# A change to a kernel

A Trainium2 kernel in raw Bass. Each change is traced through the code before it is run; then its result is given, and at the end why.

## The inputs

From the reference program:

~~~python
D_MODEL = 1024
BATCH = 1
SEQ = 1024
DEPTH = 1
DEC_BATCH = 8
DEC_SEQ = 1
PAST_LEN = 2048
PAGE_SIZE = 128
N_HEADS = 8
N_KV_HEADS = 2
GQA = N_HEADS // N_KV_HEADS
HEAD_DIM = 64
NSA_WIDTH = N_HEADS * HEAD_DIM
KV_WIDTH = 2 * N_KV_HEADS * HEAD_DIM
N_GATES = 3 * N_HEADS
CMP_LEN = 32
CMP_STRIDE = 16
CMP_RATIO = CMP_LEN // CMP_STRIDE
SEL_BLOCK = 64
N_SELECT = 16
WINDOW = 512
Q_BLOCK = 128
SSM_WIDTH = D_MODEL - NSA_WIDTH
SSM_GROUP = 16
SSM_GROUPS = SSM_WIDTH // SSM_GROUP
SSM_STATE = 64
MIX_WIDTH = NSA_WIDTH + SSM_WIDTH
IN_WIDTH = NSA_WIDTH + 3 * KV_WIDTH + N_GATES + SSM_WIDTH
D_FF = (D_MODEL * 11 // 4 + 127) // 128 * 128
CONV_W = 3
EPS = 1e-6
NEG = -1e30
BIG = 1e30
kernel_name = 'nsa_s5_hybrid_convffn_step'
~~~

The reference program's inputs, by name, type and shape:

~~~text
x_prompt: float32 [1, 1024, 1024]
x_sample: float32 [8, 1, 1024]
cache_kv_cmp: float32 [1, 160, 128, 2, 2, 64]
cache_kv_sel: float32 [1, 160, 128, 2, 2, 64]
cache_kv_win: float32 [1, 8, 512, 2, 2, 64]
state_ssm_re: float32 [1, 8, 32, 64]
state_ssm_im: float32 [1, 8, 32, 64]
state_ffn_conv: float32 [1, 8, 2, 5632]
page_table: int32 [8, 16]
norm_mix: float32 [1, 1024]
w_in: float32 [1, 1024, 1816]
pe_cmp: float32 [1, 2, 32, 64]
w_cmp: float32 [1, 2, 32, 64, 64]
ssm_a_re: float32 [1, 32, 64]
ssm_a_im: float32 [1, 32, 64]
ssm_log_dt: float32 [1, 32]
ssm_b_re: float32 [1, 32, 64, 16]
ssm_b_im: float32 [1, 32, 64, 16]
ssm_c_re: float32 [1, 32, 16, 64]
ssm_c_im: float32 [1, 32, 16, 64]
ssm_d: float32 [1, 512]
w_glu: float32 [1, 512, 1024]
b_glu: float32 [1, 1024]
w_out: float32 [1, 1024, 1024]
norm_ffn: float32 [1, 1024]
w_up: float32 [1, 1024, 5632]
conv_w: float32 [1, 3, 5632]
conv_b: float32 [1, 5632]
w_down: float32 [1, 2816, 1024]
norm_final: float32 [1024]
~~~

## The kernel

This version passes the check below. Parts that the changes do not touch are left out, as marked.

~~~python
import concourse.bass as bass
from concourse import mybir
F32 = mybir.dt.float32
F32R = mybir.dt.float32r
BF16 = mybir.dt.bfloat16
I32 = mybir.dt.int32
U32 = mybir.dt.uint32
ALU = mybir.AluOpType
ACT = mybir.ActivationFunctionType
AX = mybir.AxisListType
P = 128
D_MODEL = 1024
SEQ = 1024
NB = 8
TOK = SEQ + NB
TG = TOK // 3
KD = D_MODEL // P
NT = SEQ // P
NH, NKV, HD = 8, 2, 64
GQA = NH // NKV
NSAW = NH * HD
KVW = 2 * NKV * HD
NGATE = 3 * NH
SSMW = D_MODEL - NSAW
CUT_KV = NSAW
CUT_U = NSAW + 3 * KVW + NGATE
# ... lines 27 to 33 left out
WIN = 512
G, PS, GC = 32, 64, 16
NJ = G // 2
CH = 8
NCH = SEQ // CH
DFF = 2816
NF = DFF // P
SCALE = HD ** -0.5
EPS = 1e-6
# ... lines 43 to 50 left out
def plan(nc, k):
    def at(name, shape, dtype, offset):
        size = 4 if dtype in (F32, F32R, I32, U32) else 2
        for d in shape[1:]:
            size *= d
        assert BASE + offset + size <= nc.sbuf_usable_end, (name, offset, size)
        return nc.alloc_sbuf_tensor_at(name, shape, dtype, offset=BASE + offset), (offset + size + 31) // 32 * 32
    BASE = 16512
    k.at = at
    k.ident, o = at("ident", [P, P], F32, 0)
    k.ones, o = at("ones", [P, P], F32, o)
    k.identb, o = at("identb", [P, P], BF16, o)
    k.mask_new, o = at("mask_new", [P, P], BF16, o)
    k.mask_old, o = at("mask_old", [P, P], BF16, o)
    k.mask_cmp, o = at("mask_cmp", [P, NT, 64], BF16, o)
    k.seen_cmp, o = at("seen_cmp", [P, 64], F32, o)
# ... lines 67 to 72 stand in the diff
    k.xT, o = at("xT", [P, KD, TOK], F32, 9216)
    k.off_mix = o
    k.mixT, o = at("mixT", [P, KD, TOK], F32, o)
    k.off_u = o
# ... lines 77 to 81 left out
    k.kv, o = at("kv", [P, NT + 1, KVG], F32, o)
    k.off_tmp = o
def stage_load(nc, k):
    at = k.at
    k.xtok, o = at("xtok", [P, NT, D_MODEL], F32, k.off_q)
# ... lines 87 to 92 stand in the diff
    xt_ready = nc.alloc_semaphore("xt_ready")
# ... lines 94 to 99 stand in the diff
            xv = k.dram["x_prompt"][0].rearrange("(t p) d -> p t d", p=P)
            for n in range(2):
                sp.dma_start(k.xtok[:, 4 * n:4 * n + 4], xv[:, 4 * n:4 * n + 4]).then_inc(x_loaded[n], 16)
            sp.dma_start(k.xs[:], k.dram["x_sample"].rearrange("b s d -> (b s) d")).then_inc(x_loaded[1], 16)
        @block.gpsimd
        def _(pool):
            pool.memset(k.ident[:], 0.0).then_inc(const_made, 1)
# ... lines 107 to 121 left out
            pool.affine_select(out=k.seen_cmp[:], in_=k.ones[:, 0:64], compare_op=ALU.is_ge, fill=0.0,
                               base=-31, pattern=[[-SUB, 64]], channel_multiplier=1).then_inc(const_made, 1)
        @block.scalar
        def _(act):
            for n, v in enumerate((k.dram["norm_mix"][0], k.dram["norm_ffn"][0], k.dram["norm_final"], k.dram["b_glu"][0])):
                act.dma_start(k.vrow[8 * n:8 * n + 8], v.rearrange("(a p) -> a p", p=P)).then_inc(vec_loaded, 16)
# ... lines 128 to 137 stand in the diff
        @block.tensor
        def _(pe):
            pe.wait_ge(const_made, 3)
            for t in range(NT):
                if t % 4 == 0:
                    pe.wait_ge(x_loaded[t // 4], 16 if t == 0 else 32)
# ... lines 144 to 153 left out
            mm.then_inc(xt_ready, 1)
            pe.wait_ge(vec_loaded, 8 * 16)
            pe.wait_ge(xt_dve, 5)
            pe.transpose(k.ps[:, 1, 0:32], k.vrow[:], k.ident[0:32, 0:32])
            for n in range(4):
                mm = pe.transpose(k.ps[:, 1, 32 + 2 * NF * n:32 + 2 * NF * (n + 1)], k.crow[:, n],
                                  k.ident[0:2 * NF, 0:2 * NF])
# ... lines 161 to 209 stand in the diff
    k.w_qu, o = at("w_qu", [P, KD, NSAW], F32, o)
# ... lines 211 to 217 stand in the diff
    rows_out = nc.alloc_semaphore("rows_out")
    cmp_out = nc.alloc_semaphore("cmp_out")
    k.cmp_rows_stored = (cmp_out, 16 * NT)
    k.stores.append(k.cmp_rows_stored)
    n_rows_out = [0]
# ... lines 223 to 235 stand in the diff
            outs = [k.dram["p_kv_cmp"], k.dram["p_kv_sel"], k.dram["p_kv_win"]]
            for t in range(NT):
                sp.wait_ge(left_act, NQ + t + 1)
# ... lines 239 to 246 left out
            for n, out in enumerate((k.dram["s_kv_cmp"], k.dram["s_kv_sel"], None)):
                dst = k.dram["s_kv_win"][0, :, WIN - 1] if out is None else out[0, :, 0]
                rows_to(dst.rearrange("b a h d -> b (a h d)"), k.kv[0:NB, NT, n * KVW:(n + 1) * KVW])
            rows_to(k.dram["s_kv_win"][0, :, 0:WIN - 1].rearrange("b t a h d -> b t (a h d)"),
# ... lines 251 to 265 stand in the diff
                                           hT[:, a, c * TG:c * TG + TG], **on)
                    elif kind == "kv":
                        n = P if t < NT else NB
# ... lines 269 to 277 left out
        def leave(eng, copy, half, left):
            for j, (kind, t) in enumerate(JOBS):
# ... lines 280 to 287 left out
                else:
                    s = slice(half * SSMW // 2, (half + 1) * SSMW // 2)
                    src = k.ps[0:(P if t < CH else NB), bank + half, 0:256]
                    if t < CH:
                        ins = copy(k.U[:, half * G // 2:(half + 1) * G // 2, CH - 1 - t, :],
                                   src.rearrange("p (g c) -> p g c", c=GC))
                    else:
                        ins = copy(k.us[:, s], src)
# ... lines 296 to 304 stand in the diff
    def __init__(self, nc, eng, name):
        self.eng, self.sem, self.count = eng, nc.alloc_semaphore(name), 0
    def __call__(self, ins):
# ... lines 308 to 310 left out
def stage_compress(nc, k):
    at = k.at
    k.tile, _ = at("tile", [P, 2, SUB, 2 * NKV, HD], F32, k.off_mix)
# ... lines 314 to 339 left out
    with nc.Block() as block:
        @block.sync
        def _(sp):
            wv = k.dram["w_cmp"][0]
# ... lines 344 to 360 left out
        def _(pool):
            pool.iota(k.lane[:], pattern=[[0, 1]], base=0, channel_multiplier=1).then_inc(lane_made, 1)
            pool.wait_ge(rows_known, 1)
            rows = k.dram["cache_kv_cmp"][0].rearrange("n (r s) x h d -> (n r) (s x h d)", s=SUB)
            for b in range(NB):
                j = b + 1
                if j >= 2:
                    pool.wait_ge(transposed, FILLS * (j - 1))
                pool.indirect_dma_start(k.tile[:, j % 2].rearrange("n s c d -> n (s c d)"), None, rows,
                                        bass.IndirectOffsetOnAxis(ap=k.rows_of[:, b:b + 1], axis=0)
                                        ).then_inc(tile_in[j % 2], 16)
        @block.tensor
        def _(pe):
# ... lines 374 to 380 left out
            def multiply(j, f, n):
                x, quad = f // 4, f % 4
                for h in range(NKV):
                    for a in range(2):
                        mm = pe.matmul(k.ps[:, 4 + 2 * (j % 2) + h, x * P:x * P + n],
                                       k.w_c[:, x, 2 * quad + a].rearrange("p r e -> p (r e)"),
                                       k.rowsT[:, f % 4, h, a, 0:n], start=(quad == 0 and a == 0), stop=(quad == 3 and a == 1))
                mm.then_inc(multiplied, 1)
# ... lines 389 to 422 left out
        def _(act):
            def shift(j, n):
                act.wait_ge(multiplied, FILLS * (j + 1))
                if j >= 2:
                    act.wait_ge(combined, j - 1)
                act.activation(k.late[:, j % 2, :, :, 0:n],
                               k.ps[HD:P, 4 + 2 * (j % 2):6 + 2 * (j % 2), 0:2 * P].rearrange("p h (x n) -> p h x n", x=2)[:, :, :, 0:n],
                               ACT.Copy).then_inc(shifted, 1)
            move(act, lambda o, i: act.activation(o, i, ACT.Copy), 0, moved_act, shift)
# ... lines 432 to 459 left out
def stage_prompt_compressed(nc, k):
    at = k.at
    k.oacc, _ = at("oacc", [P, NT, NSAW], F32, k.off_mix + 4 * TOK * 4)
# ... lines 463 to 470 left out
    powered = nc.alloc_semaphore("pc_powered")
    weighed = nc.alloc_semaphore("pc_weighed")
    turned = nc.alloc_semaphore("pc_turned")
    turned_out = nc.alloc_semaphore("pc_turned_out")
    valued = nc.alloc_semaphore("pc_valued")
    kept = nc.alloc_semaphore("pc_kept")
    gated = nc.alloc_semaphore("gated")
    v_turned = nc.alloc_semaphore("pc_v_turned")
    with nc.Block() as block:
        @block.tensor
        def _(pe):
# ... lines 482 to 494 left out
            def values(i):
# ... lines 496 to 507 left out
                for h in range(NH):
                    half = slice(64 * (h % 2), 64 * (h % 2) + 64)
# ... lines 510 to 518 left out
        def _(act):
            def keep(i):
                bank = 4 + 2 * (i % 2)
                act.activation(k.oacc[:, i].rearrange("p (a b d) -> p a b d", a=4, b=2),
                               k.ps[:, bank:bank + 2, 0:4 * HD].rearrange("p b (a d) -> p a b d", a=4),
                               ACT.Copy).then_inc(kept, 1)
# ... lines 525 to 574 left out
def stage_attend(nc, k):
    at = k.at
    k.kT, _ = at("kT", [P, 2, NKV, SEQ], F32R, k.off_mix)
    k.topT, _ = at("topT", [P, 2, 2 * GQA, P], F32R, k.off_q)
# ... lines 579 to 583 left out
    k.k_up, _ = at("k_up", [P, 4, 4 * P], F32R, o - 8192)
# ... lines 585 to 600 left out
    powered = nc.alloc_semaphore("a_powered")
    valued = nc.alloc_semaphore("a_valued")
    weighed = nc.alloc_semaphore("a_weighed")
    added = nc.alloc_semaphore("a_added")
# ... lines 605 to 646 left out
    with nc.Block() as block:
        @block.sync
        def _(sp):
            for b in range(NB):
                for h in range(NH):
                    r = NH * (b % (NB // 2)) + h
                    sp.dma_start(k.grow[r:r + 1, b // (NB // 2), :], k.gates[b:b + 1, NT, 3 * h:3 * h + 3]).then_inc(grow_in, 16)
            sp.wait_ge(grow_in, 16 * NB * NH)
# ... lines 655 to 723 left out
        def _(act):
# ... lines 725 to 731 left out
            def upper(g):
                if g >= 2:
                    act.wait_ge(scored, scores_to(g - 2, 1))
                for half in range(2):
                    act.activation(k.q_up[HD * half:HD * half + HD, g % 2], q_of(g), ACT.Copy).then_inc(q_upper, 1)
# ... lines 737 to 739 left out
            for n, (g, br, b) in enumerate(SCORES):
# ... lines 741 to 746 left out
                act.activation(probs[br][:, b - first].rearrange("p h q -> p (h q)"), k.ps[:, 4 + n % 2, :], ACT.Exp,
                               scale=SCALE).then_inc(powered, 1)
        @block.gpsimd
        def _(pool):
            for g in range(len(GROUPS)):
                pool.wait_ge(q_upper, 2 * g + 2)
                if g >= 2:
                    pool.wait_ge(scored, scores_to(g - 2, 1))
                pool.tensor_tensor(k.q_rest[HD:P, g % 2], q_of(g), k.q_up[0:HD, g % 2].bitcast(F32), ALU.subtract
                                   ).then_inc(rest_high, 1)
# ... lines 757 to 823 left out
def stage_turn_attention(nc, k):
    turned = nc.alloc_semaphore("t_turned")
    kept_act = nc.alloc_semaphore("t_kept_act")
    kept_dve = nc.alloc_semaphore("t_kept_dve")
    with nc.Block() as block:
        @block.tensor
        def _(pe):
            for i in range(NT):
                for a in range(4):
                    mm = pe.transpose(k.ps[:, i, a * P:a * P + P], k.oacc[:, i, a * P:a * P + P], k.ident[:])
                mm.then_inc(turned, 1)
        @block.scalar
        def _(act):
            for i in range(0, NT, 2):
                act.wait_ge(turned, i + 1)
                act.activation(k.mixT[:, 0:4, i * P:i * P + P], k.ps[:, i, :].rearrange("p (a q) -> p a q", a=4), ACT.Copy)
        @block.vector
        def _(dve):
            for i in range(1, NT, 2):
                dve.wait_ge(turned, i + 1)
                dve.tensor_copy(k.mixT[:, 0:4, i * P:i * P + P], k.ps[:, i, :].rearrange("p (a q) -> p a q", a=4))
class Steps:
    def __init__(self, nc, name, steps):
        self.sem, self.steps, self.base = nc.alloc_semaphore(name), steps, 0
# ... lines 848 to 857 left out
    at = k.at
# ... lines 859 to 885 left out
        def _(pe):
            for br in range(2):
                mm = pe.transpose(k.ps[:, 0, br * NB:br * NB + NB], k.kv[0:NB, NT, KVW * (1 + br):KVW * (1 + br) + P],
                                  k.ident[0:NB, 0:NB])
            mm.then_inc(kn_turned, 1)
        @block.vector
        def _(dve):
            dve.memset(k.qsm[:], 0.0).then_inc(zeroed, 1)
            dve.wait_ge(zeroed, 1)
            for kvh in range(NKV):
                hs = slice(kvh * GQA, (kvh + 1) * GQA)
                dve.tensor_copy(k.qsm[HD * kvh:HD * kvh + HD, :, hs], k.qT[:, hs, SEQ:TOK].rearrange("d h b -> d b h"))
            dve.wait_ge(kn_turned, 1)
            dve.tensor_copy(k.knT[:].rearrange("p a b -> p (a b)"), k.ps[:, 0, 0:2 * NB])
def stage_sample_attention(nc, k):
    at = k.at
# ... lines 902 to 915 left out
    k.sbuf, _ = at("sbuf", [R, PAST + 32], F32, k.off_mix + 4 * TOK * 4)
    k.keyT, _ = at("keyT", [P, 4, 4, P], F32, k.off_mix + 4 * TOK * 4 + (PAST + 32) * 4)
# ... lines 918 to 922 left out
    w_in = nc.alloc_semaphore("s_win_in")
    turned = nc.alloc_semaphore("s_turned")
# ... lines 925 to 938 left out
        def _(sp):
            for n in range(2):
                if n:
                    sp.wait_ge(vt, n)
                sp.dma_start(k.wrows[:].rearrange("p b s c -> p b (s c)"),
                             k.dram["cache_kv_win"][0, NH2 * n:NH2 * n + NH2].rearrange("b (p s) x h d -> p b (s x h d)", p=P)
                             ).then_inc(w_in, 16)
# ... lines 946 to 948 left out
            def gather(b):
                if b >= 2:
                    pool.wait_ge(turned, FILLS * (b - 1))
                pool.indirect_dma_start(tiles[b % 2][:].rearrange("p s c -> p (s c)"), None, rows,
                                        bass.IndirectOffsetOnAxis(ap=k.rows_of[:, b:b + 1], axis=0)
                                        ).then_inc(t_in[b % 2], 16)
# ... lines 955 to 1154 left out
def cmul(link, dve, out, a, b, tmp, conj=False):
# ... lines 1156 to 1162 left out
    at = k.at
# ... lines 1164 to 1169 left out
    k.H, _ = at("H", [P, 2, NJ, NCH + 1], F32, k.off_z)
    k.Bw, _ = at("Bw", [P, 2, NJ, CH, GC], F32, k.off_z)
    k.H_end, o = at("H_end", [P, 2], F32, k.off_z + 2 * NJ * (NCH + 1) * 4)
    k.KK, _ = at("KK", [GC, G, P], F32, k.off_u)
# ... lines 1174 to 1176 left out
    k.E, _ = at("E", [P, 2, NJ, NCH], F32, k.off_mix + 4 * TOK * 4)
# ... lines 1178 to 1186 left out
    k.Bin, _ = at("Bin", [P, 2, NJ, GC], F32, k.off_tt + 2 * NJ * NCH * 4)
    k.dd, _ = at("dd", [GC, G, GC], F32, k.off_q)
    k.PA, o = at("PA", [NJ, 20, P], F32, k.off_tt)
def stage_ssm_parameters(nc, k):
    at = k.at
    k.Cin, _ = at("Cin", [GC, 2, G, PS], F32, k.off_mix + 4 * TOK * 4)
# ... lines 1193 to 1203 left out
    k.hrow, _ = at("hrow", [P, 2, P], F32, k.off_z + 2 * NJ * NCH * 4 - 1024)
    k.dcol, _ = at("dcol", [GC, G], F32, k.off_ssm_end)
    k.ldt, _ = at("ldt", [NJ, 2], F32, k.off_ssm_end + 128)
    DT, X, MAG, TH, COS, SIN, ABR, ABI, FR, FI, DEN, ZR, T0, T1, T2, ARE, AIM = range(17)
    k.pt, _ = at("pt", [P, 2, NJ], F32, k.off_ssm_end + 256)
    SHORT = (ABR, ABI, FR, FI, MAG, COS, SIN)
    with nc.Block() as block:
# ... lines 1211 to 1262 left out
        def _(pool):
# ... lines 1264 to 1267 left out
            tmp = [k.TZ[:, 16 * n:16 * n + 16].rearrange("p g q -> p (g q)")[:, 0:NJ * PS].rearrange("p (j c) -> p j c", c=PS) for n in range(2)]
# ... lines 1269 to 1280 left out
        def _(dve):
# ... lines 1282 to 1330 left out
            for m in (1, 2, 4):
                a = [k.pw[:, n, 1:m + 1] for n in range(2)]
                b = [bc(k.pw[:, n, m], 1, m) for n in range(2)]
                tmp = [k.tt[:, n].rearrange("p j c -> p (j c)")[:, 1024:1024 + m * NJ].rearrange("p (a j) -> p a j", j=NJ) for n in range(2)]
# ... lines 1335 to 1347 left out
            tmp = [k.tt[:, n].rearrange("p j c -> p (j c)")[:, 1024:1024 + NJ * GC].rearrange("p (j c) -> p j c", c=GC) for n in range(2)]
# ... lines 1349 to 1364 left out
def stage_ssm_states(nc, k):
# ... lines 1366 to 1375 left out
    at = k.at
    k.ends, _ = at("ends", [P, 3, 2, P], F32, k.off_tt)
# ... lines 1378 to 1381 left out
    with nc.Block() as block:
        @block.sync
        def _(sp):
            sp.wait_ge(kk_kept, 5)
            for s in range(CH):
                sp.dma_start(k.TZ[GC * s:GC * s + GC, :, (CH - 1 - s) * GC:], k.KK[:, :, 0:(s + 1) * GC]).then_inc(tz_in, 16)
            sp.wait_ge(tz_in, 16 * CH)
        @block.tensor
        def _(pe):
# ... lines 1391 to 1414 left out
            for x in range(4):
                if x >= 2:
                    pe.wait_ge(kk_kept, x - 1)
                for a in range(4):
                    for g2 in range(2):
                        half = slice(PS * g2, PS * g2 + PS)
# ... lines 1421 to 1431 left out
        def _(pool):
            pool.tensor_copy(k.decay[:], bc(k.PB[:, 4], 2, NCH)).then_inc(decayed, 1)
            pool.wait_ge(decayed, 1)
            pool.memset(k.decay[:, :, 0:1], 0.0).then_inc(decayed, 1)
# ... lines 1436 to 1458 left out
        def _(dve):
            link = Link(nc, dve, "st_link")
            E = [k.E[:, n] for n in range(2)]
            tmp = [k.tt[:, n] for n in range(2)]
# ... lines 1463 to 1494 left out
def stage_ssm_outputs(nc, k):
    at = k.at
    k.Y, _ = at("Y", [P, CH, SSMW], F32, k.off_u)
    k.gT, o = at("gT", [P, 4, TOK], F32, k.off_z + 2 * NJ * (NCH + 1) * 4)
    k.ys, o = at("ys", [NB, SSMW], F32, o)
    k.w_glu_sb, _ = at("w_glu_sb", [P, 4, 2 * SSMW], F32, k.off_q)
    k.sig, _ = at("sig", [P, 2, TOK], F32, k.off_q + 16384)
# ... lines 1502 to 1506 left out
    w_in = nc.alloc_semaphore("w_glu_in")
# ... lines 1508 to 1510 left out
    with nc.Block() as block:
        @block.sync
        def _(sp):
            sp.dma_start(k.w_glu_sb[:], k.dram["w_glu"][0].rearrange("(a p) n -> p a n", p=P)).then_inc(w_in, 16)
        @block.tensor
        def _(pe):
            for x in range(4):
                for g2 in range(2):
                    for a in range(4):
                        j = 4 * x + a
                        half = slice(PS * g2, PS * g2 + PS)
# ... lines 1522 to 1528 left out
            for g2 in range(2):
                for j in range(NJ):
                    half = slice(PS * g2, PS * g2 + PS)
# ... lines 1532 to 1581 left out
        def _(dve):
            for t in range(1, CH, 2):
                dve.wait_ge(g_turned, t + 1)
                dve.tensor_copy(k.gT[:, :, t:SEQ:CH], k.ps[:, t, :].rearrange("p (a n) -> p a n", a=4)).then_inc(g_dve, 1)
            dve.wait_ge(g_turned, CH + 1)
            dve.tensor_copy(k.gT[:, :, SEQ:TOK], k.ps[:, 0, 0:4 * NB].rearrange("p (a n) -> p a n", a=4)).then_inc(g_dve, 1)
            for b in range(4):
                dve.wait_ge(sigm, b + 1)
                dve.scalar_tensor_tensor(k.mixT[:, 4 + b].rearrange("p (c t) -> p c t", c=3), k.ps[:, 0:3, 0:TG],
                                         k.vcol[:, 24 + b:25 + b], k.sig[:, b % 2].rearrange("p (c t) -> p c t", c=3),
# ... lines 1592 to 1598 stand in the diff
    with nc.Block() as block:
        @block.sync
        def _(sp):
            for q in range(4):
                sp.dma_start(k.w_out_sb[:, :, 2 * P * q:2 * P * (q + 1)],
                             k.dram["w_out"][0].rearrange("(a p) n -> p a n", p=P)[:, :, 2 * P * q:2 * P * (q + 1)]).then_inc(w_in, 16)
                sp.wait_ge(w_in, 16 * (q + 1))
        @block.tensor
        def _(pe):
            for d in range(KD):
                pe.wait_ge(w_in, 16 * (d // 2 + 1))
                if d >= 2:
                    pe.wait_ge(added, d - 1)
                for a in range(KD):
                    for c in range(3):
# ... lines 1614 to 1625 stand in the diff
    k.h_up, o = at("h_up", [P, KD, TOK], F32R, k.off_u)
    k.w_raw, o = at("w_raw", [P, 2, KD, P], F32, o)
    k.w_split, o = at("w_split", [P, 2, 2, KD, P], F32R, o)
    k.wd_raw, o = at("wd_raw", [P, KD, P], F32, o)
    k.wd_split, o = at("wd_split", [P, 2, KD, P], F32R, o)
    k.hu, o = at("hu", [P, 2, TOK + 2], F32, o)
    k.cv, o = at("cv", [P, 2, TOK], F32, o)
    k.gated, o = at("gated", [P, 2, TOK], F32R, o)
# ... lines 1634 to 1640 stand in the diff
    h_upper = nc.alloc_semaphore("h_upper")
    h_split = nc.alloc_semaphore("h_split")
    a_in = nc.alloc_semaphore("w_a_in")
    g_in = nc.alloc_semaphore("w_g_in")
    d_in = nc.alloc_semaphore("w_d_in")
    w_upper = nc.alloc_semaphore("w_upper")
    w_rest = nc.alloc_semaphore("w_rest")
# ... lines 1648 to 1650 left out
    begun = nc.alloc_semaphore("u_begun")
    added = nc.alloc_semaphore("d_added")
# ... lines 1653 to 1656 left out
    gated_upper = nc.alloc_semaphore("gated_upper")
    gated_rest = nc.alloc_semaphore("gated_rest")
    own = nc.alloc_semaphore("u_own")
# ... lines 1660 to 1667 stand in the diff
    LAST = NF - 1
    def at_step(f):
        return slice(f, f + 1) if isinstance(f, int) else bass.ds(f, 1)
# ... lines 1671 to 1675 left out
    with nc.Block() as block:
        @block.sync
        def _(sp):
# ... lines 1679 to 1683 left out
            def load(f, first):
# ... lines 1685 to 1688 left out
                sp.wait_ge(w_rest, f * 3 + 2)
# ... lines 1690 to 1694 left out
            with sp.Fori(2, LAST) as f:
                load(f, False)
# ... lines 1697 to 1702 stand in the diff
                                  k.ident[0:2 * NB, 0:2 * NB])
            mm.then_inc(turned, 1)
            def product(bank, w, x, start, stop):
# ... lines 1706 to 1754 left out
            for n in range(NL):
                if n >= 2:
                    pe.wait_ge(kept, n + 1)
                for a in range(4):
                    mm = pe.transpose(k.ps[0:NB + 2, 3 + 4 * (n % 2), a * P:a * P + P], k.last[:, 4 * n + a, :], k.ident[:])
                mm.then_inc(turned, 1)
            pe.wait_ge(w_upper, 3 * NF)
# ... lines 1762 to 1782 stand in the diff
                act.activation(k.histT[:, z * NF:(z + 1) * NF].rearrange("p f b r -> p (f b r)"), k.ps[:, 3 + 4 * z, 0:NF * 16], ACT.Copy
                               ).then_inc(kept, 1)
            def leave(f, z):
                act.wait_ge(up_done, f * 2 + (z + 1))
                src = k.ps[:, 4 * z:4 * z + 3, 0:TG]
                act.activation(k.hu[:, z, 2:].rearrange("p (c t) -> p c t", c=3), src, ACT.Copy).then_inc(left, 1)
                act.wait_ge(left, f * 2 + (z + 1))
                act.activation(k.cv[:, z], k.hu[:, z, 2:], ACT.Identity, bias=k.ccol[:, 3, at_step(f + z * NF)],
                               scale=k.ccol[:, 2, at_step(f + z * NF)]).then_inc(begun, 1)
            def body(f, first, last):
# ... lines 1793 to 1808 left out
                act.activation(k.wd_split[:, 0], k.wd_raw[:], ACT.Copy).then_inc(w_upper, 1)
            steps(act, body)
            for n in range(NL):
                act.wait_ge(turned, n + 2)
                act.activation(k.last_row[:, 4 * P * n:4 * P * (n + 1)], k.ps[0:NB + 2, 3 + 4 * (n % 2), :], ACT.Copy).then_inc(kept, 1)
# ... lines 1814 to 1819 stand in the diff
                pool.tensor_tensor(k.w_split[:, z, 1], k.w_raw[:, z], k.w_split[:, z, 0].bitcast(F32), ALU.subtract).then_inc(w_rest, 1)
            def note(f, z):
                pool.wait_ge(left, f * 2 + (z + 1))
                pool.tensor_copy(k.last[:, at_step(f + z * NF), :].rearrange("p f t -> p (f t)"),
                                 k.hu[:, z, SEQ:TOK + 2]).then_inc(noted, 1)
            for z in range(2):
                pool.wait_ge(w_upper, z + 1)
                rest(z)
            def body(f, first, last):
# ... lines 1829 to 1833 left out
                if not last:
                    pool.wait_ge(w_upper, f * 3 + 4)
                    rest(1)
                pool.wait_ge(w_upper, f * 3 + (3 if last else 5))
                pool.tensor_tensor(k.wd_split[:, 1], k.wd_raw[:], k.wd_split[:, 0].bitcast(F32), ALU.subtract).then_inc(w_rest, 1)
            steps(pool, body)
        @block.vector
# ... lines 1841 to 1849 stand in the diff
                bank = (4, 0, 4, 0, 0, 4, 0, 4)[d]
                dve.wait_ge(down_done, f * 8 + (d - 7))
                x = k.xT[:, d].rearrange("p (c t) -> p c t", c=3)
                dve.tensor_tensor(x, k.ps[:, bank:bank + 3, 0:TG], x, ALU.add).then_inc(added, 1)
# ... lines 1854 to 1864 left out
            def body(f, first, last):
# ... lines 1866 to 1876 left out
                dve.wait_ge(gated_upper, f + 1)
                dve.tensor_tensor(k.gated[:, 1], k.cv[:, 1], k.gated[:, 0].bitcast(F32), ALU.subtract).then_inc(gated_rest, 1)
# ... lines 1879 to 1937 stand in the diff
             lambda: stage_attend(nc, k),
             lambda: stage_turn_attention(nc, k),
             lambda: stage_sample_prepare(nc, k),
             lambda: stage_sample_attention(nc, k),
             lambda: (plan_ssm(nc, k), stage_ssm_parameters(nc, k)),
# ... lines 1943 to 1951 stand in the diff
            s()
    with nc.Block() as block:
        @block.sync
        def _(sp):
            for stored, count in k.stores:
                sp.wait_ge(stored, count)
# ... lines 1958 to 1966 left out
def kernel(**inputs):
# ... lines 1968 to 1974 left out
    k.dram = {}
    for name in INPUTS:
        a = _np.ascontiguousarray(inputs[name])
        arrays[f"in_{name}"] = a
        k.dram[name] = nc.dram_tensor(f"in_{name}", a.shape, _mybir.dt.from_np(a.dtype), kind="ExternalInput").ap()
    for name, shape in OUTPUTS.items():
        k.dram[name] = nc.dram_tensor(f"out_{name}", shape, _mybir.dt.float32, kind="ExternalOutput").ap()
# ... lines 1982 to 1984 left out
~~~

## The check

Each version is built for the chip and then run in the instruction-level simulator with its race detector on. The run must end, and the outputs must be finite and agree with the reference within bounds. A version can fail by a data race, a semaphore race, a deadlock, NaN or inf, wrong values, a read of memory that it has not written, or a refusal by the build. The simulator fills memory that was never written with NaN and refuses most reads of bytes that still belong to an earlier tile.

## Change 1, to the kernel above

~~~diff
--- before.py
+++ after.py
@@ -67,6 +67,7 @@
     k.vcol, o = at("vcol", [P, 32], F32, o)
     k.ccol, o = at("ccol", [P, 4, 2 * NF], F32, o)
     k.gates, o = at("gates", [P, NT + 1, NGATE], F32, o)
+    k.stat, o = at("stat", [P, 4, NT + 1], F32, o)
     k.rows_of, o = at("rows_of", [P, NB], U32, o)
     k.grow, o = at("grow", [NB // 2 * NH, 2, 3], F32, o)
     assert o <= 9216, o
@@ -87,6 +88,8 @@
     k.xs, o = at("xs", [NB, D_MODEL], F32, k.off_kv)
     k.vrow, o = at("vrow", [32, P], F32, o)
     k.crow, o = at("crow", [2 * NF, 4, P], F32, o)
+    k.square, o = at("square", [P, 2, D_MODEL], F32, o)
+    mean = Mean(nc, "mix")
     x_loaded = [nc.alloc_semaphore(f"x_loaded{n}") for n in range(2)]
     vec_loaded = nc.alloc_semaphore("vec_loaded")
     const_made = nc.alloc_semaphore("const_made")
@@ -94,6 +97,7 @@
     xt_act = nc.alloc_semaphore("xt_act")
     xt_dve = nc.alloc_semaphore("xt_dve")
     vt_ready = nc.alloc_semaphore("vt_ready")
+    k.load_sems = [*x_loaded, vec_loaded, const_made, xt_ready, xt_act, xt_dve, vt_ready]
     with nc.Block() as block:
         @block.sync
         def _(sp):
@@ -128,10 +132,18 @@
             for n in range(3):
                 act.dma_start(k.crow[:, n], k.dram["conv_w"][0, n].rearrange("(a p) -> a p", p=P)).then_inc(vec_loaded, 16)
             act.dma_start(k.crow[:, 3], k.dram["conv_b"][0].rearrange("(a p) -> a p", p=P)).then_inc(vec_loaded, 16)
+            act.wait_ge(mean.cleared, 1)
             for t in range(NT):
                 act.wait_ge(xt_ready, 2 * t + 1)
                 act.activation(k.xT[:, 0:4, t * P:t * P + P], k.ps[:, (2 * t) % 8, :].rearrange("p (a b) -> p a b", a=4),
                                ACT.Copy).then_inc(xt_act, 1)
+                act.activation(k.square[:, 0], k.xtok[:, t], ACT.Square, scale=D_MODEL ** -0.5, accum_out=k.stat[:, 0, t:t + 1]
+                               ).then_inc(mean.summed, 1)
+                act.wait_ge(mean.summed, t + 1)
+            act.wait_ge(x_loaded[1], 32)
+            act.activation(k.square[0:NB, 1], k.xs[:], ACT.Square, scale=D_MODEL ** -0.5, accum_out=k.stat[0:NB, 0, NT:NT + 1]
+                           ).then_inc(mean.summed, 1)
+            mean.root(k, act)
             act.wait_ge(vt_ready, 1)
             act.activation(k.vcol[:], k.ps[:, 1, 0:32], ACT.Copy)
             act.activation(k.ccol[:], k.ps[:, 1, 32:32 + 8 * NF].rearrange("p (a b) -> p a b", a=4), ACT.Copy)
@@ -161,49 +173,72 @@
             mm.then_inc(vt_ready, 1)
         @block.vector
         def _(dve):
+            dve.memset(k.stat[:], 1.0).then_inc(mean.cleared, 1)
             for t in range(NT):
                 dve.wait_ge(xt_ready, 2 * t + 2)
                 dve.tensor_copy(k.xT[:, 4:8, t * P:t * P + P],
                                 k.ps[:, (2 * t + 1) % 8, :].rearrange("p (a b) -> p a b", a=4)).then_inc(xt_dve, 1)
             dve.wait_ge(xt_ready, 2 * NT + 1)
             dve.tensor_copy(k.xT[:, :, SEQ:TOK], k.ps[:, 0, 0:KD * NB].rearrange("p (a b) -> p a b", a=KD))
-def stage_norm(nc, k, tag, dst, gain, tmp):
-    at = k.at
-    sq, o = at(f"sq_{tag}", [P, 2, TOK], F32, tmp)
-    rs, o = at(f"rstd_{tag}", [P, 2, TOK], F32, o)
-    squared = nc.alloc_semaphore(f"squared_{tag}")
-    summed = nc.alloc_semaphore(f"summed_{tag}")
-    inverted = nc.alloc_semaphore(f"inverted_{tag}")
-    rooted = nc.alloc_semaphore(f"rooted_{tag}")
-    with nc.Block() as block:
-        @block.scalar
-        def _(act):
-            for a in range(KD):
-                if a >= 2:
-                    act.wait_ge(summed, a - 1)
-                act.activation(sq[:, a % 2], k.xT[:, a], ACT.Square).then_inc(squared, 1)
-            act.wait_ge(inverted, 2)
-            act.activation(rs[:, 0], rs[:, 1], ACT.Sqrt).then_inc(rooted, 1)
-        @block.tensor
-        def _(pe):
-            for a in range(KD):
-                pe.wait_ge(squared, a + 1)
-                for c in range(3):
-                    mm = pe.matmul(k.ps[:, c, 0:TG], k.ones[:], sq[:, a % 2, c * TG:c * TG + TG],
-                                   start=(a == 0), stop=(a == KD - 1))
-                mm.then_inc(summed, 1)
-        @block.vector
-        def _(dve):
-            dve.wait_ge(summed, KD)
-            dve.tensor_scalar(rs[:, 0].rearrange("p (c t) -> p c t", c=3), k.ps[:, 0:3, 0:TG],
-                              1.0 / D_MODEL, EPS, ALU.mult, ALU.add).then_inc(inverted, 1)
-            dve.wait_ge(inverted, 1)
-            dve.reciprocal(rs[:, 1], rs[:, 0]).then_inc(inverted, 1)
-            dve.wait_ge(rooted, 1)
-            for a in range(KD):
-                dve.scalar_tensor_tensor(dst[:, a], k.xT[:, a], k.vcol[:, gain + a:gain + a + 1], rs[:, 0],
-                                         ALU.mult, ALU.mult)
+            dve.wait_ge(mean.summed, NT + 1)
+            mean.invert(k, dve)
+class Mean:
+    def __init__(self, nc, tag):
+        self.cleared = nc.alloc_semaphore(f"cleared_{tag}") if tag == "mix" else None
+        self.squared = nc.alloc_semaphore(f"squared_{tag}") if tag != "mix" else None
+        self.summed = nc.alloc_semaphore(f"summed_{tag}")
+        self.inverted = nc.alloc_semaphore(f"inverted_{tag}")
+    def square(self, k, act, sq, d):
+        if d >= 2:
+            act.wait_ge(self.summed, d - 1)
+        act.activation(sq[:, d % 2], k.xT[:, d], ACT.Square, scale=D_MODEL ** -0.5).then_inc(self.squared, 1)
+    def sum(self, k, pe, sq, d):
+        pe.wait_ge(self.squared, d + 1)
+        for t in range(NT + 1):
+            n = P if t < NT else NB
+            mm = pe.matmul(k.ps[0:n, 3, t * KD + d:t * KD + d + 1], sq[:, d % 2, t * P:t * P + n], k.ones[:, 0:1],
+                           start=True, stop=True)
+        mm.then_inc(self.summed, 1)
+    def gather(self, k, dve):
+        dve.wait_ge(self.summed, KD)
+        dve.tensor_reduce(k.stat[:, 0, 0:NT], k.ps[:, 3, 0:NT * KD].rearrange("p (t d) -> p t d", d=KD), AX.X, ALU.add)
+        dve.tensor_reduce(k.stat[0:NB, 0, NT:NT + 1], k.ps[0:NB, 3, NT * KD:(NT + 1) * KD], AX.X, ALU.add
+                          ).then_inc(self.inverted, 1)
+        dve.wait_ge(self.inverted, 1)
+        self.invert(k, dve, 1)
+    def invert(self, k, dve, before=0):
+        dve.tensor_scalar(k.stat[:, 1], k.stat[:, 0], EPS, None, ALU.add).then_inc(self.inverted, 1)
+        dve.wait_ge(self.inverted, before + 1)
+        dve.reciprocal(k.stat[:, 2], k.stat[:, 1]).then_inc(self.inverted, 1)
+        self.done = before + 2
+    def root(self, k, act, done=2):
+        act.wait_ge(self.inverted, done)
+        act.activation(k.stat[:, 3], k.stat[:, 2], ACT.Sqrt)
+class Scaling:
+    def __init__(self, nc, k, tag, gain, place):
+        self.gain, self.k = gain, k
+        self.factor, _ = k.at(f"factor_{tag}", [P, TOK], F32, place)
+        self.spread = nc.alloc_semaphore(f"spread_{tag}")
+        self.kept = nc.alloc_semaphore(f"factor_kept_{tag}")
+        self.normed = nc.alloc_semaphore(f"normed_{tag}")
+    def multiply(self, pe):
+        k = self.k
+        for t in range(NT + 1):
+            n = P if t < NT else NB
+            mm = pe.matmul(k.ps[:, 4 + t // 4, t % 4 * P:t % 4 * P + n], k.stat[0:n, 3, t:t + 1].broadcast_to([n, P]),
+                           k.ident[0:n, 0:n], start=True, stop=True)
+        mm.then_inc(self.spread, 1)
+    def keep(self, act):
+        act.wait_ge(self.spread, 1)
+        act.activation(self.factor[:], self.k.ps[:, 4:7, :].rearrange("p a n -> p (a n)")[:, 0:TOK], ACT.Copy).then_inc(self.kept, 1)
+    def scale(self, dve, a):
+        k = self.k
+        if a == 0:
+            dve.wait_ge(self.kept, 1)
+        dve.scalar_tensor_tensor(k.mixT[:, a], k.xT[:, a], k.vcol[:, self.gain + a:self.gain + a + 1], self.factor[:],
+                                 ALU.mult, ALU.mult).then_inc(self.normed, 1)
 def stage_project(nc, k):
+    nc.clear_and_free_semaphores(k.load_sems)
     at = k.at
     hT = k.mixT
     k.w_kvg, o = at("w_kvg", [P, KD, KVG], F32, k.off_tmp)
@@ -211,7 +246,6 @@
     wv = k.dram["w_in"][0].rearrange("(k p) n -> p k n", p=P)
     w_q = nc.alloc_semaphore("w_q")
     w_kv = nc.alloc_semaphore("w_kv")
-    w_u = nc.alloc_semaphore("w_u")
     projected = nc.alloc_semaphore("projected")
     left_act = nc.alloc_semaphore("left_act")
     left_dve = nc.alloc_semaphore("left_dve")
@@ -223,13 +257,14 @@
     NQ = NSAW // P
     JOBS = [("q", b) for b in range(NQ)] + [("kv", t) for t in range(NT + 1)] + [("u", t) for t in range(CH + 1)]
     KVH = KVG // 2
+    scaling = Scaling(nc, k, "mix", 0, k.off_u)
     with nc.Block() as block:
         @block.sync
         def _(sp):
             sp.dma_start(k.w_qu[:], wv[:, :, 0:NSAW]).then_inc(w_q, 16)
             sp.dma_start(k.w_kvg[:], wv[:, :, CUT_KV:CUT_U]).then_inc(w_kv, 16)
             sp.wait_ge(projected, NQ)
-            sp.dma_start(k.w_qu[:], wv[:, :, CUT_U:CUT_U + SSMW]).then_inc(w_u, 16)
+            sp.dma_start(k.w_qu[:], wv[:, :, CUT_U:CUT_U + SSMW]).then_inc(w_q, 16)
             def rows_to(dst, src, stored=rows_out):
                 n_rows_out[0] += 16 * (stored is rows_out)
                 sp.dma_start(dst, src).then_inc(stored, 16)
@@ -251,15 +286,18 @@
                     k.dram["cache_kv_win"][0, :, 1:WIN].rearrange("b t a h d -> b t (a h d)"))
         @block.tensor
         def _(pe):
+            scaling.multiply(pe)
             for j, (kind, t) in enumerate(JOBS):
                 bank = 4 * (j % 2)
                 if j >= 2:
                     pe.wait_ge(left_act, j - 1)
                     pe.wait_ge(left_dve, j - 1)
                 if t == 0:
-                    pe.wait_ge({"q": w_q, "kv": w_kv, "u": w_u}[kind], 16)
+                    pe.wait_ge(*{"q": (w_q, 16), "kv": (w_kv, 16), "u": (w_q, 32)}[kind])
                 for a in range(KD):
                     on = dict(start=(a == 0), stop=(a == KD - 1))
+                    if j == 0:
+                        pe.wait_ge(scaling.normed, a + 1)
                     if kind == "q":
                         for c in range(3):
                             mm = pe.matmul(k.ps[:, bank + c, 0:TG], k.w_qu[:, a, t * P:t * P + P],
@@ -296,9 +334,12 @@
                 ins.then_inc(left, 1)
         @block.scalar
         def _(act):
+            scaling.keep(act)
             leave(act, lambda o, i: act.activation(o, i, ACT.Copy), 0, left_act)
         @block.vector
         def _(dve):
+            for a in range(KD):
+                scaling.scale(dve, a)
             leave(dve, dve.tensor_copy, 1, left_dve)
     k.stores.append((rows_out, n_rows_out[0]))
 class Link:
@@ -1592,7 +1633,9 @@
                                          ALU.add, ALU.mult).then_inc(glu_out, 1)
 def stage_w_out(nc, k):
     at = k.at
-    k.w_out_sb, _ = at("w_out_sb", [P, KD, D_MODEL], F32, k.off_u)
+    k.w_out_sb, o = at("w_out_sb", [P, KD, D_MODEL], F32, k.off_u)
+    k.sq_ffn, o = at("sq_ffn", [P, 2, TOK], F32, o)
+    mean = Mean(nc, "ffn")
     w_in = nc.alloc_semaphore("w_out_in")
     product = nc.alloc_semaphore("o_product")
     added = nc.alloc_semaphore("o_added")
@@ -1614,12 +1657,22 @@
                         mm = pe.matmul(k.ps[:, 4 * (d % 2) + c, 0:TG], k.w_out_sb[:, a, d * P:d * P + P],
                                        k.mixT[:, a, c * TG:c * TG + TG], start=(a == 0), stop=(a == KD - 1))
                 mm.then_inc(product, 1)
+                if d:
+                    mean.sum(k, pe, k.sq_ffn, d - 1)
+            mean.sum(k, pe, k.sq_ffn, KD - 1)
+        @block.scalar
+        def _(act):
+            for d in range(KD):
+                act.wait_ge(added, d + 1)
+                mean.square(k, act, k.sq_ffn, d)
+            mean.root(k, act, 3)
         @block.vector
         def _(dve):
             for d in range(KD):
                 dve.wait_ge(product, d + 1)
                 x = k.xT[:, d].rearrange("p (c t) -> p c t", c=3)
                 dve.tensor_tensor(x, k.ps[:, 4 * (d % 2):4 * (d % 2) + 3, 0:TG], x, ALU.add).then_inc(added, 1)
+            mean.gather(k, dve)
 def plan_ffn(nc, k):
     at = k.at
     k.h_rest, _ = at("h_rest", [P, KD, TOK], F32R, k.off_mix)
@@ -1634,7 +1687,10 @@
     k.histT, o = at("histT", [P, 2 * NF, NB, 2], F32, o)
     k.last, o = at("last", [P, 2 * NF, NB + 2], F32, o)
     k.hist_row, _ = at("hist_row", [2 * NB, 2 * DFF], F32, o)
-    k.last_row, _ = at("last_row", [NB + 2, 2 * DFF], F32, o)
+    k.last_row, o = at("last_row", [NB + 2, 2 * DFF], F32, o)
+    k.off_factor = o
+    k.sq_final, o = at("sq_final", [P, 2, TOK], F32, o)
+    k.gain_row, o = at("gain_row", [P, D_MODEL], F32, o)
 def stage_ffn(nc, k):
     hist_in = nc.alloc_semaphore("hist_in")
     hist_out = nc.alloc_semaphore("hist_out")
@@ -1660,8 +1716,11 @@
     turned = nc.alloc_semaphore("f_turned")
     kept = nc.alloc_semaphore("f_kept")
     out = nc.alloc_semaphore("last_out")
-    k.stores.append((hist_out, 16))
+    k.stores.append((hist_out, 32))
     k.stores.append((out, 32))
+    scaling = Scaling(nc, k, "ffn", 8, k.off_factor)
+    mean = Mean(nc, "final")
+    k.gain_in = hist_out
     w_up = k.dram["w_up"][0].rearrange("(a p) (z f c) -> p a z f c", p=P, z=2, c=P)
     w_down = k.dram["w_down"][0].rearrange("(f p) n -> p f n", p=P)
     NL = 2 * NF // 4
@@ -1697,6 +1756,7 @@
             load(LAST, False)
         @block.tensor
         def _(pe):
+            scaling.multiply(pe)
             pe.wait_ge(hist_in, 16)
             for f in range(2 * NF):
                 mm = pe.transpose(k.ps[:, 3 + 4 * (f // NF), f % NF * 16:f % NF * 16 + 16], k.hist_row[:, f * P:f * P + P],
@@ -1762,21 +1822,27 @@
             pe.wait_ge(w_rest, 3 * NF)
             pe.wait_ge(gated_rest, NF)
             pe.wait_ge(left, 2 * NF)
+            pe.wait_ge(kept, NL + 2)
             for d in range(KD):
                 pe.wait_ge(added, 8 * NF + (-1 if d == 1 else (0, 0, 1, 2, 4, 3, 5, 6)[d]))
                 down(d)
+                if d >= 2:
+                    mean.sum(k, pe, k.sq_final, d - 2)
+            for d in range(KD - 2, KD):
+                mean.sum(k, pe, k.sq_final, d)
         @block.scalar
         def _(act):
             act.dma_start(k.hist_row[:], k.dram["state_ffn_conv"][0].rearrange("b r n -> (b r) n")).then_inc(hist_in, 16)
             act.dma_start(k.dram["s_ffn_conv"][0, :, 0], k.dram["state_ffn_conv"][0, :, 1]).then_inc(hist_out, 16)
+            act.dma_start(k.gain_row[:], k.dram["norm_final"].partition_broadcast(P)).then_inc(hist_out, 16)
             def upper(f, z, loaded):
                 act.wait_ge(loaded, f * 16 + 16)
                 act.activation(k.w_split[:, z, 0], k.w_raw[:, z], ACT.Copy).then_inc(w_upper, 1)
-            for a in range(2):
-                act.activation(k.h_up[:, a], k.mixT[:, a], ACT.Copy).then_inc(h_upper, 1)
+            scaling.keep(act)
             upper(0, 0, a_in)
             upper(0, 1, g_in)
-            for a in range(2, KD):
+            for a in range(KD):
+                act.wait_ge(scaling.normed, a + 1)
                 act.activation(k.h_up[:, a], k.mixT[:, a], ACT.Copy).then_inc(h_upper, 1)
             act.wait_ge(turned, 1)
             for z in range(2):
@@ -1814,6 +1880,10 @@
             act.wait_ge(kept, NL + 2)
             act.dma_start(k.dram["p_ffn_conv"][0, 0], k.last_row[0:2, :]).then_inc(out, 16)
             act.dma_start(k.dram["s_ffn_conv"][0, :, 1], k.last_row[2:, :]).then_inc(out, 16)
+            for d in range(KD):
+                act.wait_ge(added, 8 * NF + d + 1)
+                mean.square(k, act, k.sq_final, d)
+            mean.root(k, act, 3)
         @block.gpsimd
         def _(pool):
             def rest(z):
@@ -1841,9 +1911,13 @@
         def _(dve):
             dve.sem_inc(added, 8)
             dve.memset(k.hu[:, :, 0:2], 0.0).then_inc(own, 1)
-            for a in range(KD):
-                dve.wait_ge(h_upper, a + 1)
-                dve.tensor_tensor(k.h_rest[:, a], k.mixT[:, a], k.h_up[:, a].bitcast(F32), ALU.subtract).then_inc(h_split, 1)
+            for a in range(KD + 1):
+                if a < KD:
+                    scaling.scale(dve, a)
+                if a:
+                    dve.wait_ge(h_upper, a)
+                    dve.tensor_tensor(k.h_rest[:, a - 1], k.mixT[:, a - 1], k.h_up[:, a - 1].bitcast(F32), ALU.subtract
+                                      ).then_inc(h_split, 1)
             dve.wait_ge(own, 1)
             dve.wait_ge(kept, 2)
             def add(f, d):
@@ -1879,59 +1953,49 @@
             steps(dve, body)
             for d in range(KD):
                 add(NF, d)
+            mean.gather(k, dve)
 def stage_results(nc, k):
     at = k.at
     k.y_row, o = at("y_row", [P, NT, D_MODEL], F32, k.off_u)
     k.ys_row, _ = at("ys_row", [NB, D_MODEL], F32, o)
     turned = nc.alloc_semaphore("y_turned")
-    kept_act = nc.alloc_semaphore("y_kept_act")
-    kept_dve = nc.alloc_semaphore("y_kept_dve")
+    kept = nc.alloc_semaphore("y_kept")
     out = nc.alloc_semaphore("y_out")
     k.stores.append((out, 16 * (NT + 1)))
     with nc.Block() as block:
         @block.tensor
         def _(pe):
-            for t in range(NT):
+            for t in range(NT + 1):
+                n = P if t < NT else NB
                 for half in range(2):
-                    if t >= 4:
-                        pe.wait_ge(kept_dve if half else kept_act, t - 3)
+                    if 2 * t + half >= 8:
+                        pe.wait_ge(kept, 2 * t + half - 7)
                     for a in range(4):
-                        mm = pe.transpose(k.ps[:, (2 * t + half) % 8, a * P:a * P + P], k.mixT[:, 4 * half + a, t * P:t * P + P], k.ident[:])
+                        mm = pe.transpose(k.ps[0:n, (2 * t + half) % 8, a * P:a * P + P], k.xT[:, 4 * half + a, t * P:t * P + n],
+                                          k.ident[:])
                     mm.then_inc(turned, 1)
-            for half in range(2):
-                pe.wait_ge(kept_dve if half else kept_act, 5)
-                for a in range(4):
-                    mm = pe.transpose(k.ps[0:NB, half, a * P:a * P + P], k.mixT[:, 4 * half + a, SEQ:TOK], k.ident[:])
-                mm.then_inc(turned, 1)
-        @block.scalar
-        def _(act):
-            for t in range(NT):
-                act.wait_ge(turned, 2 * t + 1)
-                act.activation(k.y_row[:, t, 0:512], k.ps[:, 2 * t % 8, :], ACT.Copy).then_inc(kept_act, 1)
-            act.wait_ge(turned, 2 * NT + 1)
-            act.activation(k.ys_row[:, 0:512], k.ps[0:NB, 0, :], ACT.Copy).then_inc(kept_act, 1)
         @block.vector
         def _(dve):
-            for t in range(NT):
-                dve.wait_ge(turned, 2 * t + 2)
-                dve.tensor_copy(k.y_row[:, t, 512:], k.ps[:, (2 * t + 1) % 8, :]).then_inc(kept_dve, 1)
-            dve.wait_ge(turned, 2 * NT + 2)
-            dve.tensor_copy(k.ys_row[:, 512:], k.ps[0:NB, 1, :]).then_inc(kept_dve, 1)
+            dve.wait_ge(k.gain_in, 32)
+            for t in range(NT + 1):
+                n = P if t < NT else NB
+                for half in range(2):
+                    dve.wait_ge(turned, 2 * t + half + 1)
+                    cols = slice(512 * half, 512 * half + 512)
+                    dve.scalar_tensor_tensor(k.y_row[:, t, cols] if t < NT else k.ys_row[:, cols], k.ps[0:n, (2 * t + half) % 8, :],
+                                             k.stat[0:n, 3, t:t + 1], k.gain_row[0:n, cols], ALU.mult, ALU.mult).then_inc(kept, 1)
         @block.sync
         def _(sp):
             for t in range(NT):
-                sp.wait_ge(kept_act, t + 1)
-                sp.wait_ge(kept_dve, t + 1)
+                sp.wait_ge(kept, 2 * t + 2)
                 sp.dma_start(k.dram["y_prompt"][0, t * P:t * P + P, :], k.y_row[:, t]).then_inc(out, 16)
-            sp.wait_ge(kept_act, NT + 1)
-            sp.wait_ge(kept_dve, NT + 1)
+            sp.wait_ge(kept, 2 * NT + 2)
             sp.dma_start(k.dram["y_sample"].rearrange("b s d -> (b s) d"), k.ys_row[:]).then_inc(out, 16)
 def build(nc, k, upto=99):
     k.ps = nc.alloc_psum_tensor("ps", [P, 8, 512], F32)
     plan(nc, k)
     k.stores = []
     steps = [lambda: stage_load(nc, k),
-             lambda: stage_norm(nc, k, "mix", k.mixT, 0, k.off_u),
              lambda: stage_project(nc, k),
              lambda: stage_compress(nc, k),
              lambda: stage_prompt_compressed(nc, k),
@@ -1943,9 +2007,7 @@
              lambda: stage_ssm_states(nc, k),
              lambda: stage_ssm_outputs(nc, k),
              lambda: stage_w_out(nc, k),
-             lambda: stage_norm(nc, k, "ffn", k.mixT, 8, k.off_u),
              lambda: (plan_ffn(nc, k), stage_ffn(nc, k)),
-             lambda: stage_norm(nc, k, "final", k.mixT, 16, k.off_u),
              lambda: stage_results(nc, k)]
     for n, s in enumerate(steps):
         if n < upto:
~~~

### Trace

1. The diff in order.
- `plan`: new `k.stat` [P,4,9] among the constants.
- `stage_load`: `k.square`, `Mean("mix")` and `k.load_sems`; ACT squares `xtok` and `xs` into `stat[:,0]`; DVE clears and inverts; ACT roots.
- `stage_norm` is removed; classes `Mean` and `Scaling` are added.
- `stage_project`: `clear_and_free_semaphores`, `w_u` folded into `w_q`, factors through banks 4-6, `normed` waits.
- `stage_w_out`: `sq_ffn`, sums in bank 3.
- `plan_ffn`: `off_factor`, `sq_final`, `gain_row`.
- `stage_ffn`: `hist_out` counts to 32, scaling is fused in, and a final mean follows.
- `stage_results`: reads `xT`, one `kept`, gain applied on DVE.
- `build`: three norm stages go.

2. Constant space. ident and ones take 1024, three bf16 masks 768, mask_cmp 1024, seen_cmp 256, vcol 128, ccol 704, gates 864, stat 144 rounded to 160, rows_of 32, grow 32. The total is 4992, under 9216.

3. Load-stage statistics. DVE does `memset(k.stat, 1.0)` and increments `cleared`; ACT waits for 1. At t=0 ACT waits `xt_ready` 1, which PE posts after `x_loaded[0]` reached 16, so `xtok[:,0]` has landed. At t=4 the PE wait is `x_loaded[1]` 32, covering both DMAs on it. `square[:,0]` is rewritten only after `summed` t+1. The sample rows use `square[0:NB,1]`. `summed` ends at 9 and DVE waits NT+1 = 9. The scale 1024**-0.5 inside Square gives x²/1024. Are partitions 8 to 127 of column 8 unwritten? The memset gives them 1.0, so reciprocal and Sqrt stay finite.

4. Inversion. `tensor_scalar` makes `inverted` 1, DVE waits 1, reciprocal makes it 2, and ACT waits 2 before Sqrt. The memset precedes these writes through cleared, ACT, then summed. Could ACT block PE while waiting in `root`? All its `xt_act` increments and its `vec_loaded` DMAs come earlier. It closes. `square` ends 4096+512+2048+8192 = 14848 bytes into the kv area, which is 9*792*4 = 28512 bytes.

5. Scaling in `stage_project`. For t=0..8 the output is `ps[:,4+t//4,t%4*P...]`: banks 4 and 5 full, bank 6 columns 0 to 7. `lhsT` is stat broadcast to [n,128] and `rhs` is ident, so out[m,j] = stat[j]. Flattening banks 4-6 and cutting at 1032 matches the token order. Every group is one start/stop matmul, so cleared written-bits lose nothing. ACT waits `spread` 1, then raises `kept`; DVE scales and `normed` counts 1 to 8. Does job 1, in bank 4, overwrite the factors before ACT reads them? Job 0 waited `normed` 8, which follows `kept`. `factor` shares `off_u` with `U`, but the u jobs follow those same waits.

6. `w_q`. The first DMA brings 16. The second is issued after `projected` reaches 4, hence after PE passed the wait for 16. The u job waits 32. No mixed completions can satisfy either wait early.

7. Clear and free. `nc.clear_and_free_semaphores(k.load_sems)` is called between two Blocks. All DMA increments involved were waited: x_loaded 16 and 32, vec_loaded 128. Can a freed number be reused by `w_q` or `spread` and be incremented before the clear lands? The printed lines contain no barrier after the call, and whether the builder orders it is not printed. The Trainium skill does not say. This stays a residual risk of a semaphore race.

8. `stage_w_out`. PE sums d-1 after product d. `square(d)` waits `added` d+1 and, from d=2, `summed` d-1. At d=2 it needs sum 0, issued after product 1; no cycle. The last trip sums 6, then 7. Sums go to bank 3 columns t*8+d, up to 71; products use 0-2 and 4-6, so DVE reads another bank. The Trainium skill's PSUM page places collisions per bank and quadrant. `gather` waits 8, reduces, and `inverted` runs 1, 2, 3; root waits 3. Rows 8 to 127 of column 8 retain 1.0.

9. FFN space. off_u = 9216+33024+33024 = 75264. h_up to 108288, w_raw 116480, w_split 132864, wd_raw 136960, wd_split 145152, hu 153440, cv 161696, gated 169952, histT 172768, last 174528, last_row 197056, sq_final 205312, gain_row 209408. With BASE 16512 the end is 225920. The SBUF page's 224 KiB is 229376, and BASE already skips 16 KiB at the bottom. It fits by 3456 bytes.

10. FFN start. ACT keeps the factors, does both `upper` calls, then waits `normed` a+1 for each `h_up`. DVE scales a, then waits `h_upper` a and splits a-1 in place; at a=8 it only splits 7. ACT never waits for `h_split` there, so nothing cycles. Banks 3 and 7 take the history transposes while ACT reads 4-6. The first product's waits are partly left out; it reads `h_up`, produced after `kept`.

11. FFN end. `added` starts at 8 and has 8*22 = 176 before the last adds; final add d gives 177+d, which is what ACT waits. PE runs down 0, 1, 2, sum 0, and so on to down 7, sum 5, 6, 7. `square(2)` needs sum 0, available after down 2. Does sum 0 overwrite bank 3 while ACT still copies `last_row`? `pe.wait_ge(kept, NL + 2)` waits 13, all copies. `factor` under `sq_final` was last read before the first product ends. `stat[:,3]` is rewritten after PE's early read.

12. `hist_out` receives two DMAs of 16 each; both waiters ask for 32, so partial completions cannot pass. `norm_final` is one-dimensional, broadcast as a DMA source, which the DMA page allows.

13. Results. For half-tile i = 2t+half, PE waits `kept` i-7 from i=8; i=8 reuses bank 0 after one keep, i=17 waits 10. DVE takes one PSUM tensor, a `[n,1]` scalar and SBUF gain, legal. SP waits 2t+2, finally 18. `y_row` and `ys_row` end at off_u+36864, below `last_row` and `gain_row`. `xT` is complete because the FFN Block has ended.

14. Semaphores: 14 names go, 15 come, 8 are freed, so the peak after load falls.

15. Weighing. No certain fault appears. The riskiest new accesses are bank 3 in the FFN tail, closed by `pe.wait_ge(kept, NL + 2)`, and the cleared semaphores, whose ordering after the clear rests on the builder. The forecast is a pass, with a semaphore race as the main alternative.

Verdict before the run: it passes the check (chance of passing: 68 in 100).

### Result

The version failed with a semaphore race.

~~~text
SemaphoreRace: SP (I-296) increments semaphore 103:w_q from 0 to 16 but is not ordered after Pool (I-289), which cleared it: on hardware the increment may land before that and be discarded.
~~~

## Trying a fix

Step 7 found this: SP's I-296 raises 103:w_q unordered after Pool's clear, I-289. The new semaphores must take other numbers in this stage; clearing after they are allocated leaves the Block's end between the clear and any reuse.

~~~diff
--- before.py
+++ after.py
@@ -239,5 +239,4 @@
                                  ALU.mult, ALU.mult).then_inc(self.normed, 1)
 def stage_project(nc, k):
-    nc.clear_and_free_semaphores(k.load_sems)
     at = k.at
     hT = k.mixT
@@ -259,4 +258,5 @@
     KVH = KVG // 2
     scaling = Scaling(nc, k, "mix", 0, k.off_u)
+    nc.clear_and_free_semaphores(k.load_sems)
     with nc.Block() as block:
         @block.sync
~~~

`w_q`, `projected` and the `Scaling` semaphores now hold numbers that the clear does not touch, and `stage_compress` is the first stage that can reuse the freed eight. The fault closes if the Block's end holds every engine, Pool included although this Block gives it no work; that rule is not printed. Up to eight more numbers are in use during `stage_project`, a small count there. A later fault hidden by this one remains possible. Chance of passing: 82 in 100.

The patched version passed the check.

The run found no race once the clear follows the allocations; the patched version was not run on a chip. It cures the fault and gives up only early reuse of eight numbers. "The new semaphores must take other numbers" is too strong: an order from the clear to the first increment would serve too. That the Block's end holds Pool rests on no printed line, though the pass agrees with it.

## Why change 1 failed

An increment of a reused semaphore must be ordered after its clear, as the message requires. The Trainium skill's architecture page supports this: engines run separate instruction streams and synchronise only through semaphores. Before the change no number was cleared here, so SP's first load needed no wait. On a chip a discarded increment would leave `w_q` short of the counts 16 and 32 that PE waits for, and the kernel would hang.

The trace in hindsight. Step 7 found the place and asked the right question about `w_q`, then left it as a "residual risk" because the builder's ordering was not printed. The printed code showed the free before `nc.alloc_semaphore("w_q")` and an SP DMA with no wait in front of its increment. Order was assumed possible where no line supplied it, and step 15 ranked the pass above it.

Step 6 cleared `w_q` by its two increments and waits alone, without the clear of its number.

Step 14 miscounted. The removed names are twelve from three norm stages, `w_u` and two `kept` semaphores, which is 15. The added ones are nine in `Mean`, six in `Scaling` and one `kept`, which is 16. Fewer live semaphores did not make their reuse safe. The byte totals of steps 2, 4 and 9 recount correctly.

To carry over. When a change clears and frees semaphores, list the semaphores allocated after the free, and require for each an order from the clear to every increment, through a wait in the code or a rule of the builder that is known to hold. Finished waits on the old names do not supply that order.
